# A change to a kernel

A Trainium2 kernel in raw Bass. Each change is traced through the code before it is run; then its result is given, and at the end why.

## The inputs

From the reference program:

~~~python
D_MODEL = 1024
BATCH = 1
SEQ = 256
DEPTH = 2
EPS = 1e-6
BLOCK_Q = 128
D_FF = 2816
GLA_HEADS = 4
GLA_DK = 64
GLA_DV = 128
GLA_GATE_RANK = 16
GLA_GATE_NORMALIZER = 16.0
GLA_CHUNK = 64
FOX_HEADS = 8
FOX_DH = 64
DSA_HEADS = 16
DSA_DH = 64
DSA_LATENT = 256
IDX_HEADS = 8
IDX_DIM = 64
TOPK_MAX = 256
T5_BUCKETS = 32
T5_MAX_DIST = 128
N_EVEN = (DEPTH + 1) // 2
N_ODD = DEPTH // 2
EVEN_SIZES = (GLA_HEADS * GLA_DK, GLA_HEADS * GLA_DK, GLA_HEADS * GLA_DV, GLA_HEADS * GLA_DV, GLA_GATE_RANK,
              FOX_HEADS * FOX_DH, FOX_HEADS * FOX_DH, FOX_HEADS * FOX_DH, FOX_HEADS)
ODD_SIZES = (DSA_HEADS * DSA_DH, DSA_LATENT, IDX_HEADS * IDX_DIM, IDX_DIM, IDX_HEADS)
D_IN_EVEN = sum(EVEN_SIZES)
D_IN_ODD = sum(ODD_SIZES)
EVEN_SPLITS = tuple(int(v) for v in np.cumsum(EVEN_SIZES)[:-1])
ODD_SPLITS = tuple(int(v) for v in np.cumsum(ODD_SIZES)[:-1])
D_MIX_EVEN = GLA_HEADS * GLA_DV + FOX_HEADS * FOX_DH
D_MIX_ODD = DSA_HEADS * DSA_DH
N_HEADS = 8
def setup_inputs(seed=0):
    out = dict(first_inputs(seed))
    for name, value in second_inputs(seed + 1).items():
        if name != "x":
            out[name + "_2"] = value
    return out
def setup_inputs(seed=0):
    import zlib
    import numpy as np
    out = dict(_drawn_inputs(seed))
    spreads = {}
    factors = {'gla_b_gate': 5.069,
     'gla_norm_g': 3.243,
     'mla_kv_norm_g': 8.0,
     'final_norm_g': 2.691,
     'conv_dw_b_2': 7.91,
     'conv_ln_g_2': 26.032,
     'conv_ln_b_2': 24.769}
    for name, (base, spread) in spreads.items():
        noise = np.random.default_rng([zlib.crc32(name.encode()), seed]).standard_normal(out[name].shape)
        drawn = base * np.exp(spread * noise) if base else spread * noise
        out[name] = __import__('jax').numpy.asarray(drawn.astype(out[name].dtype))
    for name, factor in factors.items():
        out[name] = (out[name] * factor).astype(out[name].dtype)
    return out
~~~

## The kernel

This version passes the check below. Parts that the changes do not touch are left out, as marked.

~~~python
import math
from contextlib import ExitStack
import numpy as np
import concourse.bass as bass
from concourse import mybir
ALU = mybir.AluOpType
ACT = mybir.ActivationFunctionType
F32 = mybir.dt.float32
F32R = mybir.dt.float32r
I32 = mybir.dt.int32
P = 128
T = 256
# ... lines 13 to 29 left out
CONV_K = 31
CW = 512
CT = CW // P
ROT = HD // 4
ALPHA = 4 ** 0.25
RING = 3
CHUNK = 2048
BIAS_COLS = 384
# ... lines 38 to 43 stand in the diff
V_NORM, V_FINAL, V_GLA, V_MLA, V_MIXG, V_MIXB, V_FFNG, V_FFNB = 0, 48, 56, 57, 59, 75, 91, 107
V_DWB, V_CLNG, V_CLNB, V_C, V_ADA = 0, 8, 16, 24, 32
V_ROWS = (123, 128, 4 * CONV_K, 4 * CONV_K)
ROUND = 1.5 * 2 ** 23
# ... lines 48 to 65 left out
class Signal:
    def __init__(self, sem):
        self.sem, self.first, self.times, self.total = sem, {}, {}, 0
    def plan(self, stage, times):
        self.first[stage], self.times[stage] = self.total, times
        self.total += times
    def at(self, stage, n=None):
        return self.first[stage] + (self.times[stage] if n is None else n)
def shifted(value, turn, per_turn):
    return value if turn is None else turn * per_turn + value
def build(nc, A, out, upto=None):
# ... lines 77 to 81 left out
    STAGES = [("rms", "rms0"), ("ffn", "ffn0"), ("rms", "rms1"), ("even", "even"), ("rms", "rms2"), ("ffn", "ffn1"),
# ... lines 83 to 87 left out
    if upto is not None:
        STAGES = STAGES[:[s for _, s in STAGES].index(upto) + 1]
    KIND = {s: k for k, s in STAGES}
# ... lines 91 to 100 left out
    xx = sb("xx", [P, KT, 2, T], F32R)
    xh, xl = xx[:, :, 0, :], xx[:, :, 1, :]
# ... lines 103 to 111 left out
    bias_rows = nc.dram_tensor("bias_rows", (16, BIAS_COLS), F32)
# ... lines 113 to 126 left out
        def __init__(self, at=0):
            self.at = at
        def take(self, size, pattern=None, **sizes):
            v = arena[:, self.at:self.at + size]
            self.at += size
            assert self.at <= ARENA, self.at
            return v.rearrange(pattern, **sizes) if pattern else v
# ... lines 134 to 193 left out
    c = Carver()
    pm = c.take(18 * 512, "p (n t) -> p n t", n=18)
    hpad = c.take(CT * (T + CONV_K - 1), "p (c t) -> p c t", c=CT)
    cacc = c.take(CT * T, "p (c t) -> p c t", c=CT)
# ... lines 198 to 204 stand in the diff
    ang, turns, red = c.take(T), c.take(T), c.take(T)
    posi = c.take(T).bitcast(I32)
    part_turns = c.take(T)
    c = Carver(9 * 1024)
# ... lines 209 to 211 left out
    psum = ctx.enter_context(nc.psum_tensor("bank", [P, 8, 512], F32))
    bank = [psum[:, i, :] for i in range(8)]
# ... lines 214 to 227 left out
    x_ready = signal("x_ready")
# ... lines 229 to 233 left out
    xh_made = signal("xh_made")
    xl_made = signal("xl_made")
# ... lines 236 to 269 left out
    pool_step = signal("pool_step")
# ... lines 271 to 276 left out
    conv_made = signal("conv_made")
    rope_pe = signal("rope_pe")
    rope_dve = signal("rope_dve")
    ao_made = signal("ao_made")
    cln_pe = signal("cln_pe")
    cln_act = signal("cln_act")
    cln_dve = signal("cln_dve")
    merged = signal("merged")
    y_out = signal("y_out")
# ... lines 286 to 293 left out
    for kind, s in STAGES:
# ... lines 295 to 312 left out
        if kind == "odd":
            proj_out.plan(s, 7)
            xh_made.plan(s, 8)
            xl_made.plan(s, 8)
            x_ready.plan(s, 4)
            xstage = s
            heads_of[s] = 16
        if kind == "mod":
            for g in (xn_made, xh_made, xl_made):
                g.plan(s, KT)
        if kind == "mix":
# ... lines 324 to 332 stand in the diff
            for g, n in ((stat_made, 2), (root_made, 2), (cen_made, 4), (sq_made, 4), (rstd_made, 1), (ln_made, KT), (x_ready, KT)):
                g.plan(s, n)
            xstage = s
        if kind == "sq":
            y_out.plan(s, KT)
        if s in heads_of:
            for g in (score_made, ns_made, p_made, pn_made, pt_made, pt_out, pv_made):
                g.plan(s, heads_of[s])
# ... lines 341 to 351 left out
    def xr(stage, k):
        src = x_of[stage]
# ... lines 354 to 358 left out
    def vec(tile, row):
        return vecT[:, tile, row:row + 1]
# ... lines 361 to 371 left out
    M_DVE = {n: i + 1 for i, n in enumerate([*(f"scored{i}" for i in eight), "c", "mask"])}
    ODD = [0, "small", 1, "wuk", "index", 2, "csq", "top", 3, "cnorm", "top", 4, "top", "K", 5, "top", "V", "mask", 6]
    ODD_COLS = [1280, 1536, 1024, 0, 256, 512, 768]
    O_C, O_QI, O_Q = 2, 0, 3
    SEARCH_ROUNDS = TOPK // 8 // ODD.count("top")
    MIX = [0, 1, 2, 3, "glu", 4, 5, "ropeq", 6, 7, "ropek", 8, 9]
# ... lines 378 to 383 stand in the diff
    def half(h):
        return slice(HD * (h % 2), HD * (h % 2) + HD)
    def in_slots(first, h, pj=pj):
        t = h // 2
        return pj[half(h), first + t // 2, (t % 2) * T:(t % 2 + 1) * T]
    def att_of(s):
        if s == "even":
# ... lines 391 to 414 left out
    def down_chunks(s):
        n_in, steps = ffn_chunks(s)
        c = base[s] + n_in * steps
        for g in range(4):
            k = 0
            for j, n in enumerate(DOWN[KIND[s]]):
                yield g, j, c, k, n
                c, k = c + 1, k + n
# ... lines 423 to 429 stand in the diff
    for s in ADA_OF:
        ada_summed.plan(s, ADA_PER_FFN)
        ada_made.plan(s, 1)
# ... lines 433 to 435 left out
    def _(sp):
# ... lines 437 to 445 left out
        for name, pattern, row, tile in t0:
            src = A[name].rearrange(pattern, d=P)
            sp.dma_start(rows[row:row + src.shape[0], tile, :], src).then_inc(in_loaded.sem, 16)
        for l in range(2):
            src = A["conv_dw_w_2"][l].rearrange("j (k d) -> (j k) d", d=P)
            sp.dma_start(rows[0:src.shape[0], 2 + l, :], src).then_inc(in_loaded.sem, 16)
# ... lines 452 to 461 left out
        def load(c, src, view, turn=None, per_turn=0):
            if c >= RING:
                sp.wait_ge(lo_made.sem, shifted(c - RING + 1, turn, per_turn))
            sp.dma_start(raw[:, c % RING, wide(c) if turn is None else slice(0, CHUNK)].rearrange(*view[0:1], **view[1]), src).then_inc(loaded[c % RING].sem, 16)
# ... lines 466 to 520 left out
            sp.wait_ge(x_ready.sem, x_ready.at("even"))
# ... lines 522 to 525 left out
        def sp_odd(s):
            for n, col in enumerate(ODD_COLS):
# ... lines 528 to 531 left out
                if n == 4:
# ... lines 533 to 536 left out
                    src = bass.AP(bias_rows, 0, [[1, P], [BIAS_COLS, 16], [1, T]])
# ... lines 538 to 571 left out
    def _(pool):
# ... lines 573 to 592 left out
        for at in (0, 256):
# ... lines 594 to 599 left out
        def pool_odd(s):
            pool.wait_ge(bias_loaded.sem, 16)
            pool.wait_ge(mla_dve.sem, M_DVE["mask"])
            for h in range(heads_of[s]):
# ... lines 604 to 606 left out
                pool.tensor_tensor(bm[:, h % 4, P:384], bias8[:, h, ::-1], dm[:, P:384], ALU.add).then_inc(bm_made.sem, 1)
        def link(ins):
            n_step[0] += 1
            ins.then_inc(pool_step.sem, 1)
            pool.wait_ge(pool_step.sem, n_step[0])
        n_step = [0]
        def pool_ada(s):
# ... lines 614 to 617 left out
            pool.wait_ge(xl_made.sem, xl_made.at(moving))
            if s != "ffn0":
                pool.wait_ge(ada_turned.sem, int(s[3:]))
            with pool.Fori(0, ADA_PER_FFN // 2) as g:
                for slot in range(2):
# ... lines 623 to 627 left out
                    pool.tensor_tensor(tiles, tiles, csil[:, :].unsqueeze(2).broadcast_to((P, KT, T)), ALU.mult).then_inc(pool_step.sem, 1)
                    for n, size in ((1, 1024), (2, 512)):
                        pool.wait_ge(pool_step.sem, done(n))
                        pool.tensor_tensor(w[:, 0:size], w[:, 0:size], w[:, size:2 * size], ALU.add).then_inc(pool_step.sem, 1)
                    pool.wait_ge(pool_step.sem, done(3))
                    pool.tensor_tensor(arena[:, bass.ds(g * (2 * T) + (at_sum + slot * T), T)], w[:, 0:T], w[:, T:2 * T],
                                       ALU.add).then_inc(ada_summed.sem, 1)
            n_step[0] += per_chunk * ADA_PER_FFN
        def pool_rope():
# ... lines 637 to 639 left out
            for i in range(2):
# ... lines 641 to 644 left out
                src = ang
                for part in TWO_PI:
                    link(pool.tensor_scalar(part_turns, turns, part, None, ALU.mult))
                    link(pool.tensor_tensor(red, src, part_turns, ALU.subtract))
                    src = red
                link(pool.tensor_scalar(red, red, 0.5 * math.pi * i, PI_BELOW, ALU.add, ALU.min))
                pool.tensor_scalar(red, red, -PI_BELOW, None, ALU.max).then_inc(rope_made.sem, 1)
        def pool_mix(s):
            l, acc, first = int(s[3:]), cacc[:, 2:4, :], n_step[0]
            pool.wait_ge(glu_made.sem, glu_made.at(s))
# ... lines 655 to 661 stand in the diff
                    pool.wait_ge(pool_step.sem, g * 4 + (first + 3 + 2 * b))
                    pool.tensor_tensor(acc, acc, ptmp[:, b, :, :], ALU.add).then_inc(pool_step.sem, 1)
            n_step[0] += per_conv
            assert n_step[0] == pool_conv[s]
        for kind, s in STAGES:
            if kind == "odd":
# ... lines 668 to 675 left out
    def _(pe):
# ... lines 677 to 707 left out
        def pe_stats(s, tiles):
            for k in tiles:
# ... lines 710 to 713 left out
                src = xn if KIND[s] == "rms" else x
# ... lines 715 to 717 left out
        def pe_ffn(s, moving):
# ... lines 719 to 721 left out
            def pair(o, k, hi_w, lo_w, halves, start, stop):
# ... lines 723 to 752 left out
            for g, j, c, k0, n in down_chunks(s):
# ... lines 754 to 756 left out
                if g >= 2 and j == 0:
                    pe.wait_ge(x_ready.sem, x_ready.at(s, 2 * (g - 1)))
# ... lines 759 to 765 left out
        def pe_first_chunk(s, c, moving):
            pe.wait_ge(lo_made.sem, c + 1)
            for k in range(KT):
                pe.wait_ge(xl_made.sem, xl_made.at(moving, k + 1))
# ... lines 770 to 773 left out
        def pe_chunk(s, n, c, tokens_out):
            if n >= 2:
                pe.wait_ge(proj_out.sem, proj_out.at(s, n - 1))
            pe.wait_ge(lo_made.sem, c + 1)
            for m in range(2):
                for k in range(KT):
                    o = bank[2 + n % 2][:, m * T:(m + 1) * T]
                    if tokens_out:
                        tok = slice(m * P, (m + 1) * P)
                        col = slice(k * T, (k + 1) * T)
                        last = three(o, xh[:, k, tok], xl[:, k, tok], wh[:, c % RING, col], wl[:, c % RING, col],
                                     start=(k == 0), stop=(k == KT - 1))
                    else:
# ... lines 787 to 793 stand in the diff
                pe.wait_ge(merged.sem, merged.at(s, 2))
            for ks in (range(0, 4), range(4, KT)):
                for j in range(2):
                    for m in range(2):
                        for k in ks:
                            pe.wait_ge(xl_made.sem, xl_made.at(s, ready(s, k)))
                            last = three(bank[2 + j][:, m * T:(m + 1) * T], *tile_of(c0 + j, k, m, T), xh[:, k, :], xl[:, k, :],
# ... lines 801 to 803 left out
            for j in range(2, 4):
                c = c0 + j
                pe.wait_ge(lo_made.sem, c + 1)
                if j >= 2:
                    if KIND[s] == "mix":
                        pe.wait_ge(y_out.sem, y_out.at(s, j - 1))
                    else:
                        pe.wait_ge(x_ready.sem, x_ready.at(s, j - 1))
# ... lines 812 to 816 left out
        def pe_attention(s, meanwhile=None):
            H = heads_of[s]
            q, k, v, _ = att_of(s)
            def scores(h):
                if h >= 2:
                    pe.wait_ge(ns_made.sem, ns_made.at(s, h - 1))
                b = bank[4 + h % 2]
                fox = s == "even"
                for o, qt, kt in ((b[:, 0:P], slice(0, P), slice(0, P)), (b[:, P:384], slice(P, T), slice(0, T))):
                    last = pe.matmul(o, q(h)[:, qt], k(h)[:, kt], start=True, stop=not fox)
                    if fox:
                        last = pe.matmul(o, sel[32:40, h, :], fsum[32:40, kt], start=False, stop=True)
                last.then_inc(score_made.sem, 1)
            def transposes(h):
                pe.wait_ge(pn_made.sem, pn_made.at(s, h + 1))
                if h >= 2:
                    pe.wait_ge(pt_out.sem, pt_out.at(s, h - 1))
                for j in range(3):
                    at = slice(j * P, (j + 1) * P)
                    last = pe.transpose(bank[6 + h % 2][:, at], mpr[:, h % 3, at], ident[:, :])
                last.then_inc(pt_made.sem, 1)
            def output(h):
                pe.wait_ge(pt_out.sem, pt_out.at(s, h + 1))
                pair = h // 2
                if KIND[s] == "mix":
                    if pair >= 1 and h % 2 == 0:
                        pe.wait_ge(ao_made.sem, ao_made.at(s, pair))
                elif pair >= 2 and h % 2 == 0:
                    pe.wait_ge(xl_made.sem, xl_made.at(s, XL_FIRST[s] + pair - 1))
                b = bank[0 if KIND[s] == "mix" else pair % 2]
                pe.matmul(b[half(h), 0:T], v(h, 0), mpt[:, h % 2, 0:T], start=True, stop=False)
                pe.matmul(b[half(h), P:T], v(h, 1), mpt[:, h % 2, T:384], start=False, stop=True).then_inc(pv_made.sem, 1)
            for i in range(H + 3):
                if i < H:
                    scores(i)
                if meanwhile:
                    meanwhile(i)
                if 2 <= i < H + 2:
                    transposes(i - 2)
                if i >= 3:
                    output(i - 3)
# ... lines 858 to 1048 left out
        def pe_mix(s, moving):
            c0 = base[s]
            def turned(first):
                for i in range(2):
                    n = first + i
                    pe.wait_ge(proj_out.sem, proj_out.at(s, n + 1))
                    if first == X_K:
                        pe.wait_ge(rope_dve.sem, rope_dve.at(s, i + 1))
                    for m in range(2):
                        last = pe.matmul(bank[6 + i][:, m * T:(m + 1) * T], turn, pm[:, n, m * T:(m + 1) * T], start=True, stop=True)
                    last.then_inc(rope_pe.sem, 1)
            todo = {"ropeq": lambda: turned(X_Q), "ropek": lambda: turned(X_K)}
            for step in MIX:
                if step == 0:
                    pe_first_chunk(s, c0, moving)
                elif isinstance(step, int):
                    pe_chunk(s, step, c0 + step, step in (8, 9))
                elif step in todo:
                    todo[step]()
            pe.wait_ge(proj_out.sem, proj_out.at(s, 10))
# ... lines 1069 to 1077 stand in the diff
            pe.wait_ge(proj_out.sem, proj_out.at(s))
# ... lines 1079 to 1090 stand in the diff
                        kk = 4 * (n // 2) + k
                        last = three(bank[first + m // 2][:, (m % 2) * T:(m % 2 + 1) * T], wh[:, c % RING, at], wl[:, c % RING, at],
                                     xh[:, kk, :], xl[:, kk, :], start=(k == 0), stop=(k == 3))
                last.then_inc(chunk_used.sem, 1)
# ... lines 1095 to 1101 left out
        def pe_store():
            for q in range(2):
                for k in range(4 * q, 4 * q + 4):
                    pe.wait_ge(x_ready.sem, x_ready.at(xstage, k + 1))
# ... lines 1106 to 1110 left out
        for (_, before), (kind, s) in zip([(None, None)] + STAGES, STAGES):
# ... lines 1112 to 1130 left out
    def _(act):
# ... lines 1132 to 1174 left out
        def act_ffn(s):
# ... lines 1176 to 1178 left out
            def step(i, st, turn):
# ... lines 1180 to 1197 left out
                act.activation(rb, psum[:, 6:8, T:2 * T], ACT.Copy).then_inc(right_out.sem, 1)
                hi(c + 1 + RING, turn, per)
                act.wait_ge(h_made.sem, shifted(h_made.at(s, st + 1), turn, STEP_BODY))
                act.activation(hx[:, mine, 0, :], fh, ACT.Copy).then_inc(hh_made.sem, 1)
# ... lines 1202 to 1206 left out
            for g, j, c, _, _ in down_chunks(s):
                if KIND[s] == "sq" and j == len(DOWN["sq"]) - 1:
                    act.wait_ge(chunk_used.sem, c + 1)
                    for m in range(2):
# ... lines 1211 to 1213 left out
                        act.activation(qy[:, k % 4, :], bank[2 * (g % 2) + m][:, 0:T], ACT.Identity,
                                       scale=ada(int(s[2:]), 5, k, 1)).then_inc(y_out.sem, 1)
# ... lines 1216 to 1224 left out
        def act_chunk(s, n, c, func=ACT.Copy, pj=pj):
            act.wait_ge(chunk_used.sem, c + 1)
            act.activation(pj[:, n, :], bank[2 + n % 2][:, :], func).then_inc(proj_out.sem, 1)
            hi(c + RING)
        def act_attention(s, meanwhile=None):
            H = heads_of[s]
            def exps(h):
                act.wait_ge(ns_made.sem, ns_made.at(s, h + 1))
                if h >= 3:
                    act.wait_ge(pt_made.sem, pt_made.at(s, h - 2))
                act.activation(mpr[:, h % 3, 0:P], mns[:, h % 2, 0:P], ACT.Exp, bias=nm[:, h % 2, 0:1], scale=-1.0,
                               accum_out=rs[:, h % 2, 0:1])
                act.activation(mpr[:, h % 3, P:384], mns[:, h % 2, P:384], ACT.Exp, bias=nm[:, h % 2, 1:2], scale=-1.0,
                               accum_out=rs[:, h % 2, 1:2]).then_inc(p_made.sem, 1)
            def evacuate(h):
                act.wait_ge(pt_made.sem, pt_made.at(s, h + 1))
                act.activation(mpt[:, h % 2, :], bank[6 + h % 2][:, 0:384], ACT.Copy).then_inc(pt_out.sem, 1)
            def upper(pair):
# ... lines 1243 to 1248 stand in the diff
                if i < H:
                    exps(i)
                if meanwhile:
                    meanwhile(i)
                if 2 <= i < H + 2:
                    evacuate(i - 2)
                if i >= 4 and i % 2 == 0:
                    upper((i - 4) // 2)
        def act_pairs(s):
            pairs = heads_of[s] // 2
            def exps(h):
                act.wait_ge(ns_made.sem, ns_made.at(s, h + 1))
                if h >= 4:
                    act.wait_ge(pt_made.sem, pt_made.at(s, h - 3))
                for b, at in enumerate((slice(0, P), slice(P, 384))):
                    last = act.activation(pr[:, h % 4, at], ns[:, h % 4, at], ACT.Exp, bias=nm[:, h % 4, b:b + 1], scale=-1.0,
                                          accum_out=rs[:, h % 4, b:b + 1])
                last.then_inc(p_made.sem, 1)
            def evacuate(h):
                act.wait_ge(pt_made.sem, pt_made.at(s, h + 1))
                act.activation(pt[:, h % 4, :], bank[6 + h % 2][:, 0:384], ACT.Copy).then_inc(pt_out.sem, 1)
            def upper(p):
                act.wait_ge(pv_made.sem, pv_made.at(s, 2 * p + 2))
                act.activation(xh[:, X_TILE[s] + p, :], bank[p % 2][:, 0:T], ACT.Copy).then_inc(xh_made.sem, 1)
# ... lines 1273 to 1281 left out
        def act_even(s):
# ... lines 1283 to 1285 left out
            def small():
                act.wait_ge(small_made.sem, 1)
                act.activation(glow[0:16, :], bank[STAT][0:16, 0:T], ACT.Copy).then_inc(gla_act.sem, 1)
            def z():
                act.wait_ge(gla_pe.sem, G_PE["z"])
                act.activation(zs, bank[7][:, :], ACT.Copy).then_inc(gla_act.sem, 1)
# ... lines 1292 to 1297 left out
            def cumulated():
                act.wait_ge(gla_pe.sem, G_PE["G"])
                act.activation(gs.rearrange("p m t -> p (m t)"), bank[7][:, :], ACT.Copy).then_inc(gla_act.sem, 1)
# ... lines 1301 to 1336 left out
        def act_odd(s):
# ... lines 1338 to 1353 left out
            def index():
                act.wait_ge(mla_pe.sem, M_PE["widx"])
                act.activation(wixT.rearrange("p b h -> p (b h)"), bank[6][:, 0:16], ACT.Copy, scale=8 ** -0.5).then_inc(mla_act.sem, 1)
                for h in range(8):
# ... lines 1358 to 1360 left out
                    act.activation(rl[:, h % 2, :], bank[QUAD[h % 4]][:, 0:384], ACT.Relu, scale=SCALE).then_inc(mla_act.sem, 1)
            def keys():
                for g in range(4):
                    act.wait_ge(mla_pe.sem, M_PE[f"K{g}"])
                    act.activation(KTm[:, 2 * g:2 * g + 2, :].rearrange("p m t -> p (m t)"), bank[QUAD[g]][:, :], ACT.Copy).then_inc(mla_act.sem, 1)
            def values():
                for g in range(4):
                    act.wait_ge(mla_pe.sem, M_PE[f"V{g}"])
                    act.activation(Vm[:, g // 2, (g % 2) * 512:(g % 2 + 1) * 512], bank[QUAD[g]][:, :], ACT.Copy).then_inc(mla_act.sem, 1)
# ... lines 1370 to 1382 left out
        def act_mod(s, before):
            i = MODS.index(s)
            act.wait_ge(fold_made.sem, i // 2 + 1)
            for k in range(KT):
                act.wait_ge(xn_made.sem, xn_made.at(s, k + 1))
                act.activation(xh[:, k, :], xn[:, k, :], ACT.Identity, bias=fold[:, i, 1, k:k + 1]).then_inc(xh_made.sem, 1)
            hi(base[s] + 2)
        def act_ln_bias(s):
# ... lines 1391 to 1393 left out
            for k in range(KT):
                act.wait_ge(ln_made.sem, ln_made.at(s, k + 1))
                act.activation(x[:, k, :], x[:, k, :], ACT.Identity, bias=vec(0, b + KT * l + k)).then_inc(x_ready.sem, 1)
        def act_mix(s):
            l, c0 = int(s[3:]), base[s]
            if s == "mix0":
                act.wait_ge(ada_summed.sem, ada_summed.at("ffn3"))
            for step in MIX:
                if isinstance(step, int):
# ... lines 1403 to 1413 stand in the diff
            act.wait_ge(cln_pe.sem, cln_pe.at(s, 2))
            act.activation(root[:, :], bank[7][:, 0:T], ACT.Sqrt, scale=1.0 / CW, bias=epsc[:, 1:2]).then_inc(cln_act.sem, 1)
            for ct in range(CT):
# ... lines 1417 to 1423 stand in the diff
                if i == 2:
                    hi(c0 + 20 + RING)
                act.wait_ge(merged.sem, merged.at(s, i + 1))
                act.activation(xh[:, 2 * i:2 * i + 2, :], xn[:, 2 * i:2 * i + 2, :], ACT.Copy).then_inc(xh_made.sem, 1)
# ... lines 1428 to 1430 left out
        def act_scaled(s, c0, l, part):
            for j in range(4):
                act.wait_ge(chunk_used.sem, c0 + j + 1)
                if j >= 2:
                    act.wait_ge(x_ready.sem, x_ready.at(s, j - 1))
                for m in range(2):
                    last = act.activation(yt[:, j % 2, m * T:(m + 1) * T], bank[2 + j % 2][:, m * T:(m + 1) * T], ACT.Identity,
                                          scale=ada(l, part, 2 * j + m, 1))
                last.then_inc(y_out.sem, 1)
                if j < 3:
                    hi(c0 + j + RING)
        def act_ln(s):
            act.wait_ge(stat_made.sem, stat_made.at(s, 1))
            act.activation(rstd[:, :], bank[6][:, 0:T], ACT.Copy, scale=1.0 / D).then_inc(root_made.sem, 1)
# ... lines 1445 to 1448 left out
            act.activation(root[:, :], bank[7][:, 0:T], ACT.Sqrt, scale=1.0 / D, bias=epsc[:, 1:2]).then_inc(root_made.sem, 1)
            if s == STAGES[-1][1]:
                act_ln_bias(s)
        def act_store():
            for q in range(2):
                act.wait_ge(out_made.sem, q + 1)
                act.activation(xin[:, 0, q * 512:(q + 1) * 512], bank[2 * q][:, :], ACT.Copy).then_inc(out_copied.sem, 1)
# ... lines 1456 to 1475 left out
    def _(dve):
        def lo(c, turn=None, per_turn=0):
            if turn is None and c >= n_chunks:
                return
            dve.wait_ge(hi_made.sem, shifted(c + 1, turn, per_turn))
            at = wide(c) if turn is None else slice(0, CHUNK)
            dve.tensor_tensor(wl[:, c % RING, at], raw[:, c % RING, at], wh[:, c % RING, at].bitcast(F32), ALU.subtract).then_inc(lo_made.sem, 1)
# ... lines 1483 to 1508 left out
        def dve_ffn(s):
# ... lines 1510 to 1512 left out
            def step(i, st, turn):
# ... lines 1514 to 1538 left out
                dve.tensor_tensor(hx[:, mine, 1, :], fh, hx[:, mine, 0, :].bitcast(F32), ALU.subtract).then_inc(hl_made.sem, 1)
            steps_of(dve, s, step)
            last = base[s] + CHUNKS_OF[KIND[s]] - 1
            if KIND[s] == "sq":
                dve.wait_ge(x_ready.sem, x_ready.at(x_of[s]))
            for g, j, c, _, _ in down_chunks(s):
                if j == len(DOWN[KIND[s]]) - 1:
                    dve.wait_ge(chunk_used.sem, c + 1)
                    for m in range(2):
                        k = 2 * g + m
                        if KIND[s] == "ffn":
                            dve.scalar_tensor_tensor(out=x[:, k, :], in0=bank[2 * (g % 2) + m][:, 0:T], scalar=0.5, in1=x[:, k, :],
                                                     op0=ALU.mult, op1=ALU.add).then_inc(left_added.sem, 1)
                        else:
                            dve.wait_ge(y_out.sem, y_out.at(s, k + 1))
                            dve.scalar_tensor_tensor(out=x[:, k, :], in0=x[:, k, :], scalar=ALPHA, in1=qy[:, k % 4, :],
                                                     op0=ALU.mult, op1=ALU.add).then_inc(left_added.sem, 1)
                    for m in range(2):
                        k = 2 * g + m
                        scale = 0.5 if KIND[s] == "ffn" else ada(int(s[2:]), 5, k, 1)
                        dve.wait_ge(left_added.sem, left_added.at(s, k + 1))
                        dve.scalar_tensor_tensor(out=x[:, k, :], in0=bank[2 * (g % 2) + m][:, T:2 * T], scalar=scale, in1=x[:, k, :],
                                                 op0=ALU.mult, op1=ALU.add).then_inc(x_ready.sem, 1)
# ... lines 1562 to 1568 left out
        def dve_attention(s, meanwhile=None):
            H = heads_of[s]
            mask = att_of(s)[3]
            def masked(h):
# ... lines 1573 to 1575 left out
                for b, at in enumerate((slice(0, P), slice(P, 384))):
                    last = dve.tensor_tensor_reduce(mns[:, h % 2, at], bank[4 + h % 2][:, at], mask(h)[:, at], -SCALE, 3e38,
                                                    ALU.add, ALU.min, nm[:, h % 2, b:b + 1])
                last.then_inc(ns_made.sem, 1)
            def normalise(h):
                dve.wait_ge(p_made.sem, p_made.at(s, h + 1))
                link(dve.reciprocal(ri[:, h % 2, :], rs[:, h % 2, :]))
                for b, at in enumerate((slice(0, P), slice(P, 384))):
                    last = dve.tensor_scalar(mpr[:, h % 3, at], mpr[:, h % 3, at], ri[:, h % 2, b:b + 1], None, ALU.mult)
# ... lines 1585 to 1590 stand in the diff
                t = X_TILE[s] + pair
                dve.tensor_tensor(xl[:, t, :], bank[pair % 2][:, 0:T], xh[:, t, :].bitcast(F32), ALU.subtract).then_inc(xl_made.sem, 1)
            for i in range(H + 4):
                if i < H:
                    masked(i)
                if 1 <= i <= H:
# ... lines 1597 to 1601 left out
        def dve_pairs(s):
# ... lines 1603 to 1620 left out
            def rest(p):
                i = XL_FIRST[s] + p
                dve.wait_ge(xh_made.sem, xh_made.at(s, i + 1))
                t = X_TILE[s] + p
                dve.tensor_tensor(xl[:, t, :], bank[p % 2][:, 0:T], xh[:, t, :].bitcast(F32), ALU.subtract).then_inc(xl_made.sem, 1)
# ... lines 1626 to 1757 left out
        def dve_ada(s):
# ... lines 1759 to 1762 left out
            dve.tensor_scalar(adaT[:, l, 1, at], adaT[:, l, 0, at], 1.0, None, ALU.add).then_inc(ada_made.sem, 1)
# ... lines 1764 to 1776 left out
        def dve_mod(s, before):
# ... lines 1778 to 1780 left out
            def rest(k):
                dve.wait_ge(xh_made.sem, xh_made.at(s, k + 1))
                dve.scalar_tensor_tensor(out=xl[:, k, :], in0=xn[:, k, :], scalar=fold[:, i, 1, k:k + 1], in1=xh[:, k, :].bitcast(F32),
                                         op0=ALU.add, op1=ALU.subtract).then_inc(xl_made.sem, 1)
            for k in range(KT):
                dve.scalar_tensor_tensor(out=xn[:, k, :], in0=x[:, k, :], scalar=fold[:, i, 0, k:k + 1], in1=rstd[:, :],
                                         op0=ALU.mult, op1=ALU.mult).then_inc(xn_made.sem, 1)
# ... lines 1788 to 1791 left out
        def dve_ln_gain(s):
            if s == "final":
                for k in range(KT):
                    scaled(x, V_FINAL, k).then_inc(x_ready.sem, 1)
                return
            l, g = int(s[2]), V_MIXG if s[3] == "a" else V_FFNG
            for k in range(KT):
                scaled(x, g + KT * l, k).then_inc(ln_made.sem, 1)
        def dve_mix(s):
# ... lines 1801 to 1811 stand in the diff
                        dve.tensor_scalar(acc, src, w, vec(1, V_DWB + 4 * l + ct), ALU.mult, ALU.add).then_inc(conv_made.sem, 1)
                    else:
                        dve.wait_ge(conv_made.sem, conv_made.at(s, n - 1))
                        dve.scalar_tensor_tensor(out=cacc[:, ct, :] if j == CONV_K - 1 else acc, in0=src, scalar=w, in1=acc,
                                                 op0=ALU.mult, op1=ALU.add).then_inc(conv_made.sem, 1)
                del taps[:count]
            def gated():
# ... lines 1819 to 1821 left out
                dve.tensor_tensor(hpad[:, :, CONV_K - 1:], tiles(0), tiles(2), ALU.mult).then_inc(glu_made.sem, 1)
            def rope(first):
                for i in range(2):
                    n = first + i
                    dve.wait_ge(rope_pe.sem, rope_pe.at(s, (first - X_Q) + i + 1))
# ... lines 1827 to 1831 left out
                    dve.tensor_tensor(split(pm[:, n, :]), split(pm[:, n, :]), t, ALU.add).then_inc(rope_dve.sem, 1)
            todo = {"glu": gated, "ropeq": lambda: rope(X_Q), "ropek": lambda: rope(X_K)}
            for step in MIX:
                if isinstance(step, int):
                    lo(c0 + step + RING)
                    if step == 1:
                        dve_ln_gain(x_of[s])
                    if step >= X_Q:
                        convolve(TAPS_PER_STEP)
# ... lines 1841 to 1858 stand in the diff
                    i = 2 * n + q
                    last = dve.tensor_tensor(flat(xn[:, 2 * i:2 * i + 2, :]), bank[4 * n + q][:, :], pm[:, X_GA + i, :], ALU.mult)
                return last
            def merge(n):
                dve.wait_ge(chunk_used.sem, c0 + 20 + n + 1)
                for q in range(2):
                    i = 2 * n + q
                    m, t = flat(xn[:, 2 * i:2 * i + 2, :]), flat(ctmp[:, 2 * q:2 * q + 2, :])
# ... lines 1867 to 1883 stand in the diff
            link(gate_attention(1))
            lo(c0 + 19 + RING)
            merge(0)
            lo(c0 + 20 + RING)
            merge(1)
            lo(c0 + 21 + RING)
            dve.wait_ge(x_ready.sem, x_ready.at(x_of[s]))
            for j in range(4):
                dve.wait_ge(y_out.sem, y_out.at(s, j + 1))
                xs = flat(x[:, 2 * j:2 * j + 2, :])
                dve.scalar_tensor_tensor(out=xs, in0=xs, scalar=ALPHA, in1=yt[:, j % 2, :], op0=ALU.mult, op1=ALU.add).then_inc(x_ready.sem, 1)
                if j < 3:
                    lo(c0 + 22 + j + RING)
        def dve_ln(s):
            dve.wait_ge(root_made.sem, root_made.at(s, 1))
            for q in range(4):
                xs = x[:, 2 * q:2 * q + 2, :]
                last = dve.tensor_tensor(xs, xs, rstd[:, :].unsqueeze(1).broadcast_to((P, 2, T)), ALU.subtract).then_inc(cen_made.sem, 1)
# ... lines 1902 to 1908 left out
        for (_, before), (kind, s) in zip([(None, None)] + STAGES, STAGES):
# ... lines 1910 to 1947 left out
~~~

## The check

Each version is built for the chip and then run in the instruction-level simulator with its race detector on. The run must end, and the outputs must be finite and agree with the reference within bounds. A version can fail by a data race, a semaphore race, a deadlock, NaN or inf, wrong values, a read of memory that it has not written, or a refusal by the build. The simulator fills memory that was never written with NaN and refuses most reads of bytes that still belong to an earlier tile. The race detector takes semaphore waits and drains, with what follows from them, as order. Queue order serves between TensorE's matmuls and transposes, except in the row-tile case below; on another engine it does not order a compute instruction's write after an earlier compute instruction's read, whatever the distance. It also counts as data races, when nothing orders them, two engines on one PSUM bank and 32-partition quadrant, reads included; two matmuls from different row tiles of one tiling mode into one bank and quadrant; and two Pool instructions in which different Q7 cores both read or both write the same 16 partitions, the cores being counted from each operand's start partition. A wait on an engine's compute instruction covers its earlier compute instructions. Most reads of SBUF or PSUM bytes last written under another tensor's name are refused, padding included.

## Change 1, to the kernel above

~~~diff
--- before.py
+++ after.py
@@ -38,6 +38,7 @@
 ARENA = 20480
 ATT = 12 * 384
 ADA_PER_FFN = 12
+POOL_TAPS = 23
 DOWN = {"ffn": (8, 8, 6), "sq": (8, 8, 8, 8)}
 FF_TILES = FF // P
 FF2_TILES = FF2 // P
@@ -198,7 +199,6 @@
     ctmp = c.take(CT * T, "p (c t) -> p c t", c=CT)
     ao = c.take(4 * T, "p (k t) -> p k t", k=4)
     yt = c.take(2 * 512, "p (b t) -> p b t", b=2)
-    cmu = c.take(T)
     ptmp = c.take(2 * 2 * T, "p (b c t) -> p b c t", b=2, c=2)
     assert c.at <= FF2_TILES * 2 * T
     c = Carver(FF_TILES * 2 * T)
@@ -324,9 +324,9 @@
             heads_of[s] = 8
             proj_out.plan(s, 18)
             glu_made.plan(s, 1)
-            conv_made.plan(s, CONV_K * 2)
-            for g, n in ((rope_pe, 4), (rope_dve, 4), (ao_made, 4), (cln_pe, 2), (cln_act, 3 + CT), (cln_dve, 1 + CT),
-                         (xh_made, 1 + 2 + 4), (xl_made, 1 + 2 + 4), (merged, 4), (y_out, 4), (x_ready, 4)):
+            conv_made.plan(s, CONV_K * 2 + (CONV_K - POOL_TAPS) * 2)
+            for g, n in ((rope_pe, 4), (rope_dve, 4), (ao_made, 4), (cln_pe, 2), (cln_act, 2 + CT), (cln_dve, 1 + CT),
+                         (xh_made, 4 + 2 + 4), (xl_made, 4 + 2 + 4), (merged, 4), (y_out, 4), (x_ready, 4)):
                 g.plan(s, n)
             xstage = s
         if kind == "ln":
@@ -378,6 +378,7 @@
     MIX_COLS = [1536 + 256 * i for i in range(4)] + [256 * i for i in range(6)] + [2560 + 256 * i for i in range(8)]
     X_Q, X_K, X_V, X_GA, X_GC = 4, 6, 8, 10, 14
     TAPS_PER_STEP = 5
+    GATES_FROM = 2
     ROPE_STEPS = 2 + 2 * 9
     def ada(l, part, k, plus_one=0):
         return adaT[:, l, plus_one, part * KT + k:part * KT + k + 1]
@@ -423,7 +424,7 @@
     WIDTH = {c: n * 2 * P for _, s in STAGES if KIND[s] in ("ffn", "sq") for _, _, c, _, n in down_chunks(s)}
     def wide(c):
         return slice(0, WIDTH.get(c, CHUNK))
-    per_conv = 2 + 2 * (CONV_K - 1)
+    per_conv = 2 + 2 * (POOL_TAPS - 1)
     pool_conv = {f"mix{l}": 4 * 3 * ADA_PER_FFN + ROPE_STEPS + (l + 1) * per_conv for l in range(2)}
     MODS = ["mod0a", "mod0b", "mod1a", "mod1b"]
     ADA_OF = {f"ffn{i}": divmod(i * ADA_PER_FFN, 24) for i in range(4)}
@@ -655,7 +656,7 @@
             for ct in (2, 3):
                 pool.tensor_scalar(cacc[:, ct, :], hpad[:, ct, 0:T], vec(2 + l, ct), vec(1, V_DWB + 4 * l + ct), ALU.mult,
                                    ALU.add).then_inc(pool_step.sem, 1)
-            with pool.Fori(0, (CONV_K - 1) // 2) as g:
+            with pool.Fori(0, (POOL_TAPS - 1) // 2) as g:
                 for b in range(2):
                     w = vecT[:, 2 + l, bass.ds(g * (2 * CT) + ((1 + b) * CT + 2), 2)].unsqueeze(2).broadcast_to((P, 2, T))
                     pool.tensor_tensor(ptmp[:, b, :, :], hpad[:, 2:4, bass.ds(g * 2 + (1 + b), T)], w, ALU.mult).then_inc(pool_step.sem, 1)
@@ -787,7 +788,7 @@
                         last = three(o, *tile_of(c, k, m, T), xh[:, k, :], xl[:, k, :], start=(k == 0), stop=(k == KT - 1))
             last.then_inc(chunk_used.sem, 1)
         def ready(s, k):
-            return {"mix": 3 + 1 + k // 2, "even": 1 + max(0, k - 3), "odd": k + 1}[KIND[s]]
+            return {"mix": 6 + 1 + k // 2, "even": 1 + max(0, k - 3), "odd": k + 1}[KIND[s]]
         def pe_out(s, c0):
             pe.wait_ge(lo_made.sem, c0 + 2)
             if KIND[s] == "mix":
@@ -1069,9 +1070,12 @@
             pe.wait_ge(rope_dve.sem, rope_dve.at(s))
             if s == "mix0":
                 pe_ada("ffn3")
-            pe_attention(s, lambda i: pe_chunk(s, 10 + i, c0 + 10 + i, False) if i < 8 else None)
+            def gates(i):
+                n = 10 + i - GATES_FROM
+                if 10 <= n < 18:
+                    pe_chunk(s, n, c0 + n, False)
+            pe_attention(s, gates)
             pe.wait_ge(conv_made.sem, conv_made.at(s))
-            pe.wait_ge(pool_step.sem, pool_conv[s])
             for ct in range(CT):
                 last = pe.matmul(bank[6][:, 0:T], ones[:, :], cacc[:, ct, :], start=(ct == 0), stop=(ct == CT - 1))
             last.then_inc(cln_pe.sem, 1)
@@ -1079,12 +1083,12 @@
             for n in range(4):
                 c, first = c0 + 18 + n, (0, 4, 2, 6)[n]
                 if n == 1:
-                    pe.wait_ge(cln_act.sem, cln_act.at(s, 2))
+                    pe.wait_ge(cln_act.sem, cln_act.at(s, 1))
                     for ct in range(CT):
                         last = pe.matmul(bank[7][:, 0:T], ones[:, :], ctmp[:, ct, :], start=(ct == 0), stop=(ct == CT - 1))
                     last.then_inc(cln_pe.sem, 1)
                 pe.wait_ge(lo_made.sem, c + 1)
-                pe.wait_ge(xl_made.sem, xl_made.at(s, 1 if n < 2 else 3))
+                pe.wait_ge(xl_made.sem, xl_made.at(s, 4 if n < 2 else 6))
                 for m in range(4):
                     for k in range(4):
                         at = slice(k * 512 + m * P, k * 512 + (m + 1) * P)
@@ -1243,6 +1247,8 @@
                 act.wait_ge(pv_made.sem, pv_made.at(s, 2 * pair + 2))
                 if KIND[s] == "mix":
                     act.activation(ao[:, pair, :], bank[0][:, 0:T], ACT.Copy).then_inc(ao_made.sem, 1)
+                    act.wait_ge(ao_made.sem, ao_made.at(s, pair + 1))
+                    act.activation(xh[:, pair, :], ao[:, pair, :], ACT.Copy).then_inc(xh_made.sem, 1)
                     return
                 act.activation(xh[:, X_TILE[s] + pair, :], bank[pair % 2][:, 0:T], ACT.Copy).then_inc(xh_made.sem, 1)
             for i in range(H + 4):
@@ -1403,11 +1409,11 @@
                     act_chunk(s, step, c0 + step, ACT.Sigmoid if step in (2, 3) else ACT.Copy, pm)
                     if step == 1:
                         act_ln_bias(x_of[s])
-            act_attention(s, lambda i: act_chunk(s, 10 + i, c0 + 10 + i, ACT.Sigmoid, pm) if i < 8 else None)
-            act.wait_ge(ao_made.sem, ao_made.at(s))
-            act.activation(xh[:, 0:4, :], ao, ACT.Copy).then_inc(xh_made.sem, 1)
-            act.wait_ge(cln_pe.sem, cln_pe.at(s, 1))
-            act.activation(cmu, bank[6][:, 0:T], ACT.Copy, scale=1.0 / CW).then_inc(cln_act.sem, 1)
+            def gates(i):
+                n = 10 + i - GATES_FROM
+                if 10 <= n < 18:
+                    act_chunk(s, n, c0 + n, ACT.Sigmoid, pm)
+            act_attention(s, gates)
             act.wait_ge(cln_dve.sem, cln_dve.at(s, 1))
             act.activation(flat(ctmp), flat(cacc), ACT.Square).then_inc(cln_act.sem, 1)
             hi(c0 + 18 + RING)
@@ -1417,7 +1423,7 @@
                 act.wait_ge(cln_dve.sem, cln_dve.at(s, 2 + ct))
                 act.activation(ctmp[:, ct, :], cacc[:, ct, :], ACT.Silu, bias=vec(1, V_CLNB + 4 * l + ct)).then_inc(cln_act.sem, 1)
             for q in range(2):
-                act.wait_ge(cln_act.sem, cln_act.at(s, 5 + 2 * q))
+                act.wait_ge(cln_act.sem, cln_act.at(s, 4 + 2 * q))
                 act.activation(xh[:, 4 + 2 * q:6 + 2 * q, :], ctmp[:, 2 * q:2 * q + 2, :], ACT.Copy).then_inc(xh_made.sem, 1)
             hi(c0 + 19 + RING)
             for i in range(4):
@@ -1585,6 +1591,8 @@
                 last.then_inc(pn_made.sem, 1)
             def rest(pair):
                 if KIND[s] == "mix":
+                    dve.wait_ge(xh_made.sem, xh_made.at(s, pair + 1))
+                    dve.tensor_tensor(xl[:, pair, :], ao[:, pair, :], xh[:, pair, :].bitcast(F32), ALU.subtract).then_inc(xl_made.sem, 1)
                     return
                 i = XL_FIRST[s] + pair
                 dve.wait_ge(xh_made.sem, xh_made.at(s, i + 1))
@@ -1801,11 +1809,20 @@
             l, c0 = int(s[3:]), base[s]
             if s == "mix0":
                 dve.wait_ge(ada_summed.sem, ada_summed.at("ffn3"))
-            taps = [(j, ct) for j in range(CONV_K) for ct in range(2)]
+            taps = [(j, ct) for j in range(CONV_K) for ct in range(2)] + [(j, ct) for j in range(POOL_TAPS, CONV_K) for ct in (2, 3)]
             def convolve(count):
                 for j, ct in taps[:count]:
+                    w, src = vec(2 + l, j * CT + ct), hpad[:, ct, j:j + T]
+                    if ct >= 2:
+                        n = CONV_K * 2 + (j - POOL_TAPS) * 2 + ct - 2
+                        if j == POOL_TAPS:
+                            dve.wait_ge(pool_step.sem, pool_conv[s])
+                        else:
+                            dve.wait_ge(conv_made.sem, conv_made.at(s, n - 1))
+                        dve.scalar_tensor_tensor(out=cacc[:, ct, :], in0=src, scalar=w, in1=cacc[:, ct, :], op0=ALU.mult,
+                                                 op1=ALU.add).then_inc(conv_made.sem, 1)
+                        continue
                     n = j * 2 + ct
-                    w, src = vec(2 + l, j * CT + ct), hpad[:, ct, j:j + T]
                     acc = bank[1][:, ct * T:(ct + 1) * T]
                     if j == 0:
                         dve.wait_ge(glu_made.sem, glu_made.at(s))
@@ -1841,18 +1858,18 @@
                 elif step in todo:
                     todo[step]()
             def meanwhile(i):
-                if 1 <= i <= 8:
-                    lo(c0 + 9 + i + RING)
+                n = 10 + i - GATES_FROM - 1
+                if 10 <= n < 18:
+                    lo(c0 + n + RING)
                 convolve(TAPS_PER_STEP)
             if s == "mix0":
                 dve_ada("ffn3")
                 dve_fold(1)
             dve_attention(s, meanwhile)
             convolve(len(taps))
-            dve.wait_ge(xh_made.sem, xh_made.at(s, 1))
-            dve.tensor_tensor(xl[:, 0:4, :], ao, xh[:, 0:4, :].bitcast(F32), ALU.subtract).then_inc(xl_made.sem, 1)
-            dve.wait_ge(cln_act.sem, cln_act.at(s, 1))
-            dve.tensor_tensor(cacc, cacc, cmu.unsqueeze(1).broadcast_to((P, CT, T)), ALU.subtract).then_inc(cln_dve.sem, 1)
+            dve.wait_ge(cln_pe.sem, cln_pe.at(s, 1))
+            dve.scalar_tensor_tensor(out=cacc, in0=bank[6][:, 0:T].unsqueeze(1).broadcast_to((P, CT, T)), scalar=-1.0 / CW, in1=cacc,
+                                     op0=ALU.mult, op1=ALU.add).then_inc(cln_dve.sem, 1)
             def gate_attention(n):
                 dve.wait_ge(chunk_used.sem, c0 + 18 + n + 1)
                 for q in range(2):
@@ -1867,17 +1884,17 @@
                     link(dve.tensor_tensor(t, bank[4 * n + 2 + q][:, :], pm[:, X_GC + i, :], ALU.mult))
                     dve.tensor_tensor(m, m, t, ALU.add).then_inc(merged.sem, 1)
                 for i in (2 * n, 2 * n + 1):
-                    dve.wait_ge(xh_made.sem, xh_made.at(s, 3 + i + 1))
+                    dve.wait_ge(xh_made.sem, xh_made.at(s, 6 + i + 1))
                     at = slice(2 * i, 2 * i + 2)
                     dve.tensor_tensor(xl[:, at, :], xn[:, at, :], xh[:, at, :].bitcast(F32), ALU.subtract).then_inc(xl_made.sem, 1)
             link(gate_attention(0))
-            dve.wait_ge(cln_act.sem, cln_act.at(s, 3))
+            dve.wait_ge(cln_act.sem, cln_act.at(s, 2))
             link(dve.reciprocal(rstd[:, :], root[:, :]))
             for ct in range(CT):
                 dve.scalar_tensor_tensor(out=cacc[:, ct, :], in0=cacc[:, ct, :], scalar=vec(1, V_CLNG + 4 * l + ct), in1=rstd[:, :],
                                          op0=ALU.mult, op1=ALU.mult).then_inc(cln_dve.sem, 1)
             for q in range(2):
-                dve.wait_ge(xh_made.sem, xh_made.at(s, 2 + q))
+                dve.wait_ge(xh_made.sem, xh_made.at(s, 5 + q))
                 dve.tensor_tensor(xl[:, 4 + 2 * q:6 + 2 * q, :], ctmp[:, 2 * q:2 * q + 2, :],
                                   xh[:, 4 + 2 * q:6 + 2 * q, :].bitcast(F32), ALU.subtract).then_inc(xl_made.sem, 1)
             lo(c0 + 18 + RING)
~~~

### Trace

1. Inventory, in diff order.
- `POOL_TAPS = 23` is new.
- `cmu` is dropped from the arena, so `ptmp` moves down by T.
- `conv_made` is planned at 62 + 16 = 78. `cln_act` becomes 2 + CT = 6. `xh_made` and `xl_made` become 4 + 2 + 4 = 10.
- `GATES_FROM = 2` is new. `per_conv` becomes 2 + 2*22 = 46, and the Pool loop runs 11 turns.
- `ready` for mix uses 6 + 1 + k // 2.
- PE runs its gate chunks at a shifted i, and the `pool_step` wait goes. The waits on `cln_act` and `xl_made` are renumbered.
- ACT `upper` now also writes `xh[:, pair, :]`. The late copy of `ao` and the `cmu` activation go. The `cln_act` wait is renumbered.
- DVE `rest` writes `xl[:, pair, :]`. `taps` gains the pairs (23..30, 2..3). The `lo` calls shift. Centring reads bank 6 directly. Waits are renumbered.

2. Pool taps. The first two instructions do tap 0 for ct 2 and 3. The loop runs g = 0..10 with b = 0, 1, so it covers taps 1 + 2g + b: 1 and 2 first, 11 and 12 at g = 5, 21 and 22 at g = 10. That makes 23 taps, 0..22. Increments are 2 + 11*4 = 46 = `per_conv`. The in-loop wait `g * 4 + (first + 3 + 2 * b)` still fits two increments per tap. DVE takes taps 23..30, so none is missed or doubled.

3. DVE convolution of ct 2 and 3. At j = 23 the indices n are 62 and 63, each behind `dve.wait_ge(pool_step.sem, pool_conv[s])`, which covers all Pool writes of `cacc[:, 2:4]`. At j = 24, ct = 2, n = 64 and the wait is for 63 increments; the previous write of that tile was index 62, the 63rd. At j = 30, ct = 3, n = 62 + 14 + 1 = 77 and the wait is for 76; index 75 was the previous write, the 76th. The last increment brings 78, as planned. The order in `taps` agrees with n, because the first 62 entries keep `j * 2 + ct`.

4. Does dropping PE's `pool_step` wait expose `cacc`? PE keeps `pe.wait_ge(conv_made.sem, conv_made.at(s))` at 78, and the DVE instructions behind that count themselves waited for Pool. Order follows transitively.

5. Centring. `cln_pe` at 1 orders the sum in bank 6 before DVE reads it. The operand is one PSUM tensor, the other is in SBUF, and the scalar is an immediate. The Trainium skill's PSUM page allows VectorE one tensor input from PSUM. The result is cacc - sum/CW, the same value. ACT's Square waits `cln_dve.at(s, 1)` and signals `cln_act` 1, and PE's second statistic waits for 1. Chunk n = 3, with first = 6, comes later on PE than that wait, so bank 6 has been read. Sqrt is `cln_act` 2, Silu are 3..6; the waits at 4 and 6 for q = 0 and 1 cover tiles 0-1 and 2-3.

6. Counts of `xh_made` and `xl_made`: four pairs give 1..4, two ctmp halves give 5 and 6, merges 7..10. DVE waits 5 + q and 6 + i + 1; PE waits 4, 6 and 7 + k // 2. All match.

7. Gate chunks on PE: n = 8 + i, so i = 2 gives chunk 10, i = 5 gives 13, i = 9 gives 17, within `range(H + 3)` = 0..10. ACT has the same numbering within 0..11. DVE has n = 7 + i, i = 3 giving `lo(c0 + 13)` and i = 10 giving `lo(c0 + 20)`. `hi(c0 + 13)` comes from ACT's chunk 10 at i = 2, and PE needs low part 13 at its i = 5. Whether `meanwhile` runs at every i on DVE is in left-out lines 1597 to 1601. No cycle shows in the printed part.

8. What do the gate chunks read? `pe_chunk` with `tokens_out` False issues `three(o, *tile_of(c, k, m, T), xh[:, k, :], xl[:, k, :], ...)` for k in 0..7. These are the modulated inputs written by `act_mod` and `dve_mod`. All chunks through 17 need tiles 0..3 of `xh` and `xl` intact.

9. When are those tiles overwritten now? ACT calls `upper((i - 4) // 2)` at i = 4, 6, 8, 10. Its new line is `act.activation(xh[:, pair, :], ao[:, pair, :], ACT.Copy)`. At i = 4 pair is 0 and the target is `xh[:, 0, :]`. Before the change this copy stood after `act_attention`, whose `act_chunk(17)` had waited `chunk_used` for c0 + 18, so every gate read was over.

10. Is there an order in the new place? ACT at i = 4 has waited `chunk_used` for chunk 12, then `pv_made.at(s, 2)`, then its own `ao_made`. On PE `pv_made` 2 comes from `output(1)` at i = 4, which precedes chunk 13 at i = 5. So ACT's waits cover PE through chunk 12 and `output(1)`, not chunk 13.

11. Could chunk 13 wait for ACT's write instead? At i = 5 PE waits `ns_made.at(s, 4)` in `scores(5)`, `proj_out.at(s, 12)`, which is chunk 11's evacuation, and `lo_made` for c0 + 13, whose high part came from ACT at i = 2. None follows the write of `xh[:, 0, :]`. The k = 0 matmuls of chunk 13 read that tile unordered against ACT's write.

12. The same question for `xl`: DVE `rest(0)` waits `xh_made.at(s, 1)` and writes `xl[:, 0, :]`, while PE still has gate chunks reading it. Nothing printed protects those reads. Later gate chunks, for instance 17 at i = 9, would see attention outputs in tiles 0 and 1 in place of the modulated input, so the gates would also be numerically wrong. The delay through `GATES_FROM` pushes the chunks later and widens the overlap; starting at i = 0 would still leave chunks past i = 4.

13. Weighing. Tap counts, renumbered waits and centring hold. The early write of `xh[:, 0, :]` by ACT against PE's chunk 13 read is unordered on every schedule and is met in mix0. Wrong values come from the same place but follow after the race. The forecast is a data race.

Verdict before the run: it fails with a data race (chance of passing: 3 in 100).

### Result

The version failed with a data race.

~~~text
RaceCondition: Single-core race (core 0)
WRITE(xx) without proper synchronization with prior op READ(xx) which is PE instruction #6699, but this WRITE is only synchronized with PE instructions through #6670.
Prior Instruction I-8157 :  PE Matmult out=[dt.float32@bank_set+1792:[[4096, 128], [1, 256]]] in=[dt.float32r@xx_set:[[4096, 128], [1, 256]], dt.float32r@wl_set+4224:[[6144, 128], [1, 128]]] start_tensor_calc=False stop_tensor_calc=False tile_size=(128, 128) tile_position=(0, 0) 
Current Instruction I-13868 : ACT Activation wait:S[ao_made]>=1 out=[dt.float32r@xx_set:[[4096, 128], [1, 256]]] in=[dt.float32@arena_set+12408:[[20480, 128], [1, 256]], 0, 1, 0] func=ActivationFunctionType.Copy  update:S[xh_made]++1
~~~

## Trying a fix

Steps 9 to 12 found it. ACT's write waiting `ao_made` 1 is pair 0; PE #6699, `bank_set+1792`, is chunk 13's k = 0, m = 1 matmul, while ACT knows PE only through #6670. Tiles 0 to 3 must stay until chunk 17's `chunk_used`, in both `upper` and `rest`.

~~~diff
--- before.py
+++ after.py
@@ -1248,6 +1248,8 @@
                 if KIND[s] == "mix":
                     act.activation(ao[:, pair, :], bank[0][:, 0:T], ACT.Copy).then_inc(ao_made.sem, 1)
-                    act.wait_ge(ao_made.sem, ao_made.at(s, pair + 1))
-                    act.activation(xh[:, pair, :], ao[:, pair, :], ACT.Copy).then_inc(xh_made.sem, 1)
+                    if pair == 3:
+                        act.wait_ge(ao_made.sem, ao_made.at(s))
+                        for t in range(4):
+                            act.activation(xh[:, t, :], ao[:, t, :], ACT.Copy).then_inc(xh_made.sem, 1)
                     return
                 act.activation(xh[:, X_TILE[s] + pair, :], bank[pair % 2][:, 0:T], ACT.Copy).then_inc(xh_made.sem, 1)
@@ -1592,6 +1594,8 @@
             def rest(pair):
                 if KIND[s] == "mix":
-                    dve.wait_ge(xh_made.sem, xh_made.at(s, pair + 1))
-                    dve.tensor_tensor(xl[:, pair, :], ao[:, pair, :], xh[:, pair, :].bitcast(F32), ALU.subtract).then_inc(xl_made.sem, 1)
+                    if pair == 3:
+                        for t in range(4):
+                            dve.wait_ge(xh_made.sem, xh_made.at(s, t + 1))
+                            dve.tensor_tensor(xl[:, t, :], ao[:, t, :], xh[:, t, :].bitcast(F32), ALU.subtract).then_inc(xl_made.sem, 1)
                     return
                 i = XL_FIRST[s] + pair
~~~

ACT reaches `upper(3)` at i = 10, after `act_chunk` for chunk 17 at i = 9 waited `chunk_used`; DVE follows through `xh_made`. All gate reads are then over, and both counts still reach 4. Deferring only ACT would deadlock DVE's `rest(0)`, so both move. The remaining risk is left-out lines 1597 to 1601, which likely call `meanwhile` at every i and `rest` at even i from 4, and a fault that the race hid. Passing is likely. Chance of passing: 87 in 100.

The patched version passed the check.

The run confirms that the race is gone and the counts still fit in the simulator; the patched version was not run on a chip. The patch cures the fault: ACT's four copies follow chunk 17's `chunk_used`, and DVE's splits follow them through `xh_made`. It gives up the early copies of pairs 0 to 2. The four copies could also stand after `act_attention(s, gates)`, with the splits before `convolve(len(taps))`; that placement was not run.

The forecast's "would deadlock" rests on left-out call sites of `rest`. No run tested the ACT hunk alone, which is the case that it speaks of.

## Why change 1 failed

The rule that decides the case comes from the code and the message: a write must be ordered, by waits and what follows from them, after every earlier read on another engine. The Trainium skill's overview page calls unsynchronised access a real hazard. Before the change, the copy's place behind the last gate chunk's `chunk_used` protected the tiles.

A chip would be harmed: chunk 17 waits for chunk 15's evacuation, which ACT issues after overwriting tiles 0 and 1, so its gates are wrong (not run).

The trace in hindsight. The forecast was right. Steps 9 to 11 decided it, and they hold.

Step 7 rested partly on left-out lines for DVE's `meanwhile`; the patched version keeps that timing and passed, so it closes the deadlock doubt for the simulator. Step 12's second fault, `rest` writing `xl[:, pair, :]` during the gate chunks, is closed in the patched version, but where `rest` is called is left out, and its race was not run alone. The tap counts, the centring from bank 6 and the dropped `pool_step` wait all stand in the patched version.

To carry over. When a copy moves from after a loop into it, find the last reader of its destination among work interleaved in that loop, and check that the writer's waits at that trip cover this reader, not merely the producer of the copied data.
